# A change to a kernel

A Trainium2 kernel in raw Bass. Each change is traced through the code before it is run; then its result is given, and at the end why.

## The inputs

From the reference program:

~~~python
D_MODEL = 1024
BATCH = 1
SEQ = 256
DEPTH = 1
DEC_BATCH = 8
DEC_SEQ = 4
PAST_LEN = 2048
PAGE_SIZE = 128
D_CONV = D_MODEL // 2
CONV_WIDTH = 31
CONV_BUF = CONV_WIDTH - 1
D_POOL = D_MODEL // 2
POOL_WINDOWS = (2, 4, 8, 16)
N_POOL_GROUPS = len(POOL_WINDOWS)
POOL_GROUP_IN = D_POOL // N_POOL_GROUPS
POOL_GROUP_OUT = D_MODEL // N_POOL_GROUPS
POOL_BUF = max(POOL_WINDOWS) - 1
IN_COLS = 2 * D_CONV + D_POOL + 2 * D_MODEL
N_EXPERTS = 32
TOP_K = 4
D_EXPERT = D_MODEL
SWIGLU_LIMIT = 7.0
SWIGLU_ALPHA = 1.702
MOE_BLOCK = 128
N_MOD = 6
EPS = 1e-6
kernel_name = "gated_conv_pool_moe_decoder_step"
_drawn_inputs = setup_inputs
def setup_inputs(seed: int = 0) -> dict:
    key = jax.random.key(seed)
    ks = jax.random.split(key, 32)
    f32 = jnp.float32
    nrm = lambda k, shape, s: jax.random.normal(k, shape, f32) * s
    D = D_MODEL
    return {
        "x_prompt": nrm(ks[0], (BATCH, SEQ, D), 1.0),
        "x_sample": nrm(ks[1], (DEC_BATCH, DEC_SEQ, D), 1.0),
        "state_conv": nrm(ks[2], (DEPTH, DEC_BATCH, CONV_BUF, D_CONV), 0.5),
        "state_pool": nrm(ks[3], (DEPTH, DEC_BATCH, POOL_BUF, D_POOL), 1.0),
        "c_prompt": nrm(ks[4], (BATCH, D), 1.0),
        "c_sample": nrm(ks[5], (DEC_BATCH, D), 1.0),
        "w_ada": nrm(ks[6], (DEPTH, D, N_MOD * D), 0.5 * D ** -0.5),
        "b_ada": nrm(ks[7], (DEPTH, N_MOD * D), 0.02),
        "norm_mix": 1.0 + nrm(ks[8], (DEPTH, D), 0.05),
        "w_in": nrm(ks[9], (DEPTH, D, IN_COLS), D ** -0.5),
        "b_in": nrm(ks[10], (DEPTH, IN_COLS), 0.02),
        "conv_w": nrm(ks[11], (DEPTH, CONV_WIDTH, D_CONV), CONV_WIDTH ** -0.5),
        "conv_b": nrm(ks[12], (DEPTH, D_CONV), 0.02),
        "conv_ln_g": 1.0 + nrm(ks[13], (DEPTH, D_CONV), 0.05),
        "conv_ln_b": nrm(ks[14], (DEPTH, D_CONV), 0.02),
        "w_conv_out": nrm(ks[15], (DEPTH, D_CONV, D), D_CONV ** -0.5),
        "w_pool": nrm(ks[16], (DEPTH, N_POOL_GROUPS, POOL_GROUP_IN, POOL_GROUP_OUT), POOL_GROUP_IN ** -0.5),
        "pool_scale": 1.0 + nrm(ks[17], (DEPTH, D), 0.1),
        "w_out": nrm(ks[18], (DEPTH, D, D), D ** -0.5),
        "norm_ffn": 1.0 + nrm(ks[19], (DEPTH, D), 0.05),
        "w_router": nrm(ks[20], (DEPTH, D, N_EXPERTS), D ** -0.5),
        "b_router": nrm(ks[21], (DEPTH, N_EXPERTS), 0.01),
        "w_up": nrm(ks[22], (DEPTH, N_EXPERTS, D, 2 * D_EXPERT), D ** -0.5),
        "b_up": nrm(ks[23], (DEPTH, N_EXPERTS, 2 * D_EXPERT), 0.02),
        "w_down": nrm(ks[24], (DEPTH, N_EXPERTS, D_EXPERT, D), D_EXPERT ** -0.5),
        "b_down": nrm(ks[25], (DEPTH, N_EXPERTS, D), 0.02),
        "norm_final": 1.0 + nrm(ks[26], (D,), 0.05),
    }
def setup_inputs(seed=0):
    import zlib
    import numpy as np
    out = dict(_drawn_inputs(seed))
    spreads = {}
    factors = {'b_in': 2.886,
     'conv_b': 5.084,
     'conv_ln_g': 6.036,
     'conv_ln_b': 25.654,
     'b_router': 18.731,
     'b_up': 8.0,
     'b_down': 22.66,
     'pool_scale': 3.464}
    for name, (base, spread) in spreads.items():
        noise = np.random.default_rng([zlib.crc32(name.encode()), seed]).standard_normal(out[name].shape)
        drawn = base * np.exp(spread * noise) if base else spread * noise
        out[name] = __import__('jax').numpy.asarray(drawn.astype(out[name].dtype))
    for name, factor in factors.items():
        out[name] = (out[name] * factor).astype(out[name].dtype)
    return out
~~~

## The kernel

This version passes the check below. Parts that the changes do not touch are left out, as marked.

~~~python
from contextlib import ExitStack
import concourse.bass as bass
from concourse import mybir
P = 128
F32 = mybir.dt.float32
I32 = mybir.dt.int32
ALU = mybir.AluOpType
ACT = mybir.ActivationFunctionType
AX = mybir.AxisListType
D = 1024
KT = D // P
SEQ = 256
DEC_B, DEC_T = 8, 4
DEC = DEC_B * DEC_T
NT = SEQ + DEC
SEQS = 1 + DEC_B
TOK_TILES = [(0, P), (P, P), (2 * P, NT - 2 * P)]
NJ = len(TOK_TILES)
DC = D // 2
CT_ = DC // P
TAPS = 31
CBUF = TAPS - 1
WINDOWS = (2, 4, 8, 16)
PBUF = max(WINDOWS) - 1
NE = 32
TOPK = 4
LIMIT = 7.0
ALPHA = 1.702
EPS = 1e-6
SLOTS = 128
WIDTHS = (32, 64)
QW = WIDTHS[0]
NQ = SLOTS // QW
PASSES = (NT + SLOTS - 1) // SLOTS
RING = 6
COLS = 512
BANK = 512
MIXER_CHUNKS = ([("ada", i) for i in range(4)] + [("in", i) for i in range(7)] +
                [("ada", 4), ("ada", 5), ("conv_out", 0), ("ada", 6), ("ada", 7),
                 ("out", 0), ("out", 1)] + [("ada", i) for i in range(8, 12)])
NMIX = len(MIXER_CHUNKS)
MIX_AT = {c: i for i, c in enumerate(MIXER_CHUNKS)}
EXPERT_CHUNKS = 6
VEC_ROWS = {}
_at = 0
for _name, _n in (("b_ada", 48), ("b_in", 28), ("norm_mix", 8), ("norm_ffn", 8), ("norm_final", 8),
                  ("pool_scale", 8), ("conv_b", 4), ("conv_ln_g", 4), ("conv_ln_b", 4)):
    VEC_ROWS[_name] = (_at, _n)
    _at += _n
NVEC = _at
PF_W = (PBUF + SEQ) + DEC_B * (PBUF + DEC_T)
UF_W = (CBUF + SEQ) + DEC_B * (CBUF + DEC_T)
def build(nc, x_prompt, x_sample, state_conv, state_pool, c_prompt, c_sample, w_ada, b_ada, norm_mix,
# ... lines 54 to 56 left out
    with ExitStack() as ctx:
        def sb(name, shape, dt=F32):
            return ctx.enter_context(nc.sbuf_tensor(name, shape, dt))
        def sem(name):
            return ctx.enter_context(nc.semaphore(name))
        ring = sb("ring", [P, RING, KT * COLS])
        vec = sb("vec", [P, P])
        taps = sb("taps", [P, CT_, TAPS])
        rows = sb("rows", [P, NJ, D])
        wrouter = sb("wrouter", [P, KT, NE])
        wpool = sb("wpool", [P, CT_, 2 * P])
        xT = sb("xT", [P, KT, NT])
        hT = sb("hT", [P, KT, NT])
        sq = sb("sq", [P, KT, NT])
        uv = sb("uv", [P, KT, NT])
        sg = sb("sg", [P, 2 * KT * NT])
        ufull = sb("ufull", [P, CT_ * UF_W])
        pf = sb("pf", [P, CT_ * PF_W])
        pa = sb("pa", [P, CT_ * PF_W])
        pb = sb("pb", [P, CT_ * PF_W])
        modT = sb("modT", [P, 6 * KT, SEQS])
        silc = sb("silc", [P, KT, SEQS])
        rtab = sb("rtab", [P, NQ, NJ, NE + 1])
        sel = sb("sel", [P, SLOTS])
        ident = sb("ident", [P, P])
# ... lines 82 to 89 left out
        brout = sb("brout", [P, NE])
# ... lines 91 to 93 left out
        rankm = sb("rankm", [P, NJ, NE + 1])
        cntf = sb("cntf", [1, NE + 3])
        cnti = sb("cnti", [1, NE + 3], I32)
        tap_rows = pa[0:TAPS, 0:DC]
        vec_rows = pb[:, 0:P]
        bdown = wpool[0:NE, :, :].rearrange("p g n -> p (g n)")
        wT = pa[0:NE, 0:NT]
        lg, mask, eq, cum = (ufull[:, a:a + NJ * NE].rearrange("p (j e) -> p j e", e=NE)
                             for a in range(2 * NJ * SLOTS + NT, 2 * NJ * SLOTS + NT + 4 * NJ * NE, NJ * NE))
        a = 2 * NJ * SLOTS + NT + 4 * NJ * NE
        starts = ufull[:, a:a + NQ * NE].rearrange("p (q e) -> p q e", e=NE)
        sconv_rows = sg[0:120, 2 * D:2 * D + 2 * DC].rearrange("p (j d) -> p j d", j=2)
        c_rows = sg[0:SEQS, 3 * D:4 * D]
        spool_rows = sg[0:120, 4 * D:4 * D + DC]
        sgT = sg[:, :].rearrange("p (t n) -> p t n", n=NT)
        hgT = sg[:, 0:KT * SLOTS].rearrange("p (k s) -> p k s", s=SLOTS)
        oT = sg[:, KT * SLOTS:2 * KT * SLOTS].rearrange("p (h n) -> p h n", h=2)
        otok = sg[:, 2 * KT * SLOTS:3 * KT * SLOTS].rearrange("p (h n) -> p h n", h=2)
        yrow = sg[:, 3 * KT * SLOTS:4 * KT * SLOTS]
        bup = hT[:, :, :].rearrange("p k n -> p (k n)")[:, 0:2 * D]
        hot = ufull[:, 0:NJ * SLOTS].rearrange("p (j s) -> p j s", s=SLOTS)
        hotw = ufull[:, NJ * SLOTS:2 * NJ * SLOTS].rearrange("p (j s) -> p j s", s=SLOTS)
        comb = ufull[:, 2 * NJ * SLOTS:2 * NJ * SLOTS + NT]
        glu = pf[:, 0:2 * BANK].rearrange("p (h n) -> p h n", h=2)
        sig = pa[:, 0:2 * BANK].rearrange("p (h n) -> p h n", h=2)
        lin = pb[:, 0:2 * BANK].rearrange("p (h n) -> p h n", h=2)
        uf = ufull[:, :].rearrange("p (c n) -> p c n", c=CT_)
        uf_p = uf[:, :, 0:CBUF + SEQ]
        uf_s = uf[:, :, CBUF + SEQ:UF_W].rearrange("p c (s t) -> p c s t", s=DEC_B)
# ... lines 123 to 133 left out
        def vcol(name, i):
            return vec[:, VEC_ROWS[name][0] + i:VEC_ROWS[name][0] + i + 1]
        def vcols(name):
            a, n = VEC_ROWS[name]
            return vec[:, a:a + n]
        def decoded(ap):
            return ap[:, :, SEQ:NT].rearrange("p k (s t) -> p k s t", t=DEC_T)
        ps = ctx.enter_context(nc.psum_tensor("ps", [P, 8, BANK], F32))
        ld_vec = sem("ld_vec")
        ld_x = sem("ld_x")
        ld_c = sem("ld_c")
        ld_taps = sem("ld_taps")
        ld_state = sem("ld_state")
        ld_bup = sem("ld_bup")
        bup_clear = sem("bup_clear")
        sel_ready = sem("sel_ready")
        ld_late = sem("ld_late")
        ld_bdown = sem("ld_bdown")
        landed = [sem(f"landed{i}") for i in range(RING)]
        chunk_used = sem("chunk_used")
        consts = sem("consts")
        zeroed = sem("zeroed")
# ... lines 156 to 171 left out
        pooled = sem("pooled")
# ... lines 173 to 183 left out
        m_ready = sem("m_ready")
# ... lines 185 to 205 left out
        hot_ready = sem("hot_ready")
        hotw_ready = sem("hotw_ready")
        gathered = sem("gathered")
        hg_out = sem("hg_out")
        glu_out = sem("glu_out")
        sig_out = sem("sig_out")
        lin_clip = sem("lin_clip")
        gs_out = sem("gs_out")
        o_ready = sem("o_ready")
        y_out = sem("y_out")
# ... lines 216 to 218 left out
        added = sem("added")
        comb_turned = sem("comb_turned")
# ... lines 221 to 233 left out
        UP_BANKS = (0, 1, 2, 0, 1, 2)
        HG_BANK = 3
        T_BANK = 5
        BD_BANKS = (0, 1, 2, 7)
        SUM_ORDER = (0, 2, 1, 3, 4, 6, 5, 7)
        GAT = NE + 1
        block = ctx.enter_context(nc.Block())
        @block.sync
        def _(sp):
            def source(kind, i):
                cols = slice(i * COLS, (i + 1) * COLS)
                if kind == "conv_out":
                    return w_conv_out[0].rearrange("(k p) n -> p k n", p=P)
                w = {"ada": w_ada, "in": w_in, "out": w_out}[kind]
                return w[0].rearrange("(k p) n -> p k n", p=P)[:, :, cols]
            for c, (kind, i) in enumerate(MIXER_CHUNKS):
                if c >= RING:
                    sp.wait_ge(chunk_used, c - RING + 1)
                src = source(kind, i)
                dst = ring[:, c % RING, :].rearrange("p (k n) -> p k n", k=src.shape[1])
                sp.dma_start(dst, src).then_inc(landed[c % RING], 16)
            up = w_up[0].rearrange("e (k p) n -> e p k n", p=P)
            down = w_down[0].rearrange("e (k p) n -> e p k n", p=P)
            def expert_weights(n, e):
                for j, (w, col) in enumerate(((up, 0), (up, D), (up, COLS), (up, D + COLS),
                                              (down, 0), (down, COLS))):
                    c = NMIX + j
                    sp.wait_ge(chunk_used, n * EXPERT_CHUNKS + (c - RING + 1))
                    dst = ring[:, c % RING, :].rearrange("p (k n) -> p k n", k=KT)
                    sp.dma_start(dst, w[e, :, :, col:col + COLS]).then_inc(landed[c % RING], 16)
            with sp.Fori(0, NE) as e:
                expert_weights(e, e)
            sp.wait_ge(rank_ready, 1)
            most = sp.value_load(cnti[0:1, NE + 2:NE + 3], min_val=0, max_val=NT)
            with sp.If(most > SLOTS):
                with sp.Fori(1, PASSES) as p:
                    with sp.Fori(0, NE) as e:
                        expert_weights(p * NE + e, e)
            sp.wait_ge(fin_out, 2)
            sp.dma_start(y_prompt[0, 0:P, :], rows[:, 0, :]).then_inc(y_sent, 16)
            sp.wait_ge(fin_out, 4)
            sp.dma_start(y_prompt[0, P:2 * P, :], rows[:, 1, :]).then_inc(y_sent, 16)
            sp.wait_ge(fin_out, 6)
            sp.dma_start(y_sample.rearrange("b t d -> (b t) d"), rows[0:DEC, 2, :]).then_inc(y_sent, 16)
            sp.wait_ge(y_sent, 3 * 16)
            sp.wait_ge(st_sent, 16 * (2 + 2 * DEC_B))
        @block.gpsimd
        def _(pool):
            pool.memset(ident[:, :], 0.0).then_inc(zeroed, 1)
            pool.memset(upper[:, :], 0.0).then_inc(zeroed, 1)
            pool.memset(ones[:, :], 1.0).then_inc(consts, 1)
            pool.memset(avg[:, 0, :], 1.0 / D).then_inc(consts, 1)
            pool.memset(avg[:, 1, :], 1.0 / DC).then_inc(consts, 1)
            pool.memset(epsc[:, :], EPS).then_inc(consts, 1)
            pool.wait_ge(zeroed, 2)
            pool.affine_select(out=ident[:, :], in_=ident[:, :], compare_op=ALU.not_equal, fill=1.0,
                               base=0, pattern=[[-1, P]], channel_multiplier=1).then_inc(consts, 1)
            pool.affine_select(out=upper[:, :], in_=upper[:, :], compare_op=ALU.is_ge, fill=1.0,
                               base=0, pattern=[[-1, P]], channel_multiplier=1).then_inc(consts, 1)
            pool.dma_start(new_conv_sample[0, :, 0:CBUF - DEC_T, :],
                           state_conv[0, :, DEC_T:CBUF, :]).then_inc(old_sent, 16)
            pool.dma_start(new_pool_sample[0, :, 0:PBUF - DEC_T, :],
                           state_pool[0, :, DEC_T:PBUF, :]).then_inc(old_sent, 16)
            pool.iota(iota[:, :], pattern=[[1, SLOTS]], base=0, channel_multiplier=0,
                      allow_small_or_imprecise_dtypes=True).then_inc(consts, 1)
            pool.iota(icnt[:, :, :], pattern=[[0, CT_], [1, 16]], base=1, channel_multiplier=0,
                      allow_small_or_imprecise_dtypes=True).then_inc(pool_done, 1)
            pool.wait_ge(pool_done, 1)
            for g, w in enumerate(WINDOWS):
                pool.tensor_scalar(icnt[:, g, :], icnt[:, g, :], float(w), None, ALU.min)\
                    .then_inc(consts, 1)
            (f_p, f_s), (a_p, a_s), (b_p, b_s) = pool_bufs
            pool.memset(f_p[:, :, 0:PBUF], 0.0).then_inc(pool_step, 1)
            pool.wait_ge(z_out, 3 * CT_)
            pool.wait_ge(turn_out, 16)
            pool.tensor_copy(f_p[:, :, PBUF:PBUF + SEQ], upT[:, :, 0:SEQ]).then_inc(pool_step, 1)
            for g in range(CT_):
                pool.tensor_copy(f_s[:, g, :, PBUF:PBUF + DEC_T],
                                 upT[:, g, SEQ:NT].rearrange("p (s t) -> p s t", t=DEC_T))\
                    .then_inc(pool_step, 1)
            pool.wait_ge(pool_step, 2 + CT_)
            src, dst = (f_p, f_s), (a_p, a_s)
            for g, w in enumerate(WINDOWS):
                lag, first = w // 2, w - 1
                pool.tensor_tensor(dst[0][:, g:, first:], src[0][:, g:, first:],
                                   src[0][:, g:, first - lag:PBUF + SEQ - lag], ALU.add)\
                    .then_inc(pool_step, 1)
                for q in range(g, CT_):
                    pool.tensor_tensor(dst[1][:, q, :, first:], src[1][:, q, :, first:],
                                       src[1][:, q, :, first - lag:PBUF + DEC_T - lag], ALU.add)\
                        .then_inc(pool_step, 1)
                pool.wait_ge(pool_step, 2 + CT_ + (g + 1) + sum(CT_ - q for q in range(g + 1)))
                src, dst = dst, ((b_p, b_s) if g % 2 == 0 else (a_p, a_s))
            pool.wait_ge(old_sent, 32)
            pool.wait_ge(yp_done, KT)
            pool.dma_start(bdown, b_down[0]).then_inc(ld_bdown, 16)
            pool.wait_ge(h2_turned, 2 * NJ)
            pool.memset(bup, 0.0).then_inc(bup_clear, 1)
            pool.wait_ge(bup_clear, 1)
            pool.dma_start(bup[0:NE, :], b_up[0]).then_inc(ld_bup, 16)
        @block.scalar
        def _(act):
            act.dma_start(rows[:, 0:2, :], x_prompt[0].rearrange("(j p) d -> p j d", p=P)).then_inc(ld_x, 16)
            act.dma_start(rows[0:DEC, 2, :], x_sample.rearrange("b t d -> (b t) d")).then_inc(ld_x, 16)
            act.dma_start(c_rows[0:1, :], c_prompt).then_inc(ld_c, 16)
            act.dma_start(c_rows[1:SEQS, :], c_sample).then_inc(ld_c, 16)
            for name, ap in (("b_ada", b_ada[0]), ("b_in", b_in[0]), ("norm_mix", norm_mix[0]),
                             ("norm_ffn", norm_ffn[0]), ("norm_final", norm_final),
                             ("pool_scale", pool_scale[0]), ("conv_b", conv_b[0]),
                             ("conv_ln_g", conv_ln_g[0]), ("conv_ln_b", conv_ln_b[0])):
                a, n = VEC_ROWS[name]
                act.dma_start(vec_rows[a:a + n, :], ap.rearrange("(r p) -> r p", p=P)).then_inc(ld_vec, 16)
            act.dma_start(tap_rows[:, :], conv_w[0]).then_inc(ld_taps, 16)
            act.dma_start(sconv_rows, state_conv[0].rearrange("s t d -> (s t) d")
                          .rearrange("(j p) d -> p j d", j=2)).then_inc(ld_state, 16)
            act.dma_start(spool_rows, state_pool[0].rearrange("s t d -> (s t) d")).then_inc(ld_state, 16)
            act.dma_start(wpool[:, :, :], w_pool[0].rearrange("g p n -> p g n")).then_inc(ld_late, 16)
            act.dma_start(wrouter[:, :, :], w_router[0].rearrange("(k p) n -> p k n", p=P)).then_inc(ld_late, 16)
            act.dma_start(brout[:, :], b_router.broadcast_to([P, NE])).then_inc(ld_late, 16)
            act.wait_ge(ld_c, 32)
            act.activation(sq[0:SEQS, 0:4, 0:256], c_rows.rearrange("p (k n) -> p k n", k=4),
                           ACT.Sigmoid).then_inc(silu_c, 1)
            for k in range(KT):
                act.wait_ge(turn_out, k + 2)
                if k == 0:
                    act.wait_ge(silu_c, 2)
                act.activation(sq[:, k, :], xT[:, k, :], ACT.Square).then_inc(sq1, 1)
            act.wait_ge(stat1, 1)
            act.wait_ge(consts, 4)
            act.activation(rms[:, :], ps[:, 1, 0:NT], ACT.Sqrt, bias=epsc[:, :]).then_inc(rms1, 1)
            for t in range(28):
# ... lines 365 to 368 left out
                elif t < 2 * CT_:
                    act.activation(gateT[:, t - CT_, :], src, ACT.Sigmoid, bias=bias).then_inc(z_out, 1)
                elif t < 3 * CT_:
                    act.activation(upT[:, t - 2 * CT_, :], src, ACT.Identity, bias=bias).then_inc(z_out, 1)
                else:
                    act.activation(sgT[:, t - 3 * CT_, :], src, ACT.Sigmoid, bias=bias).then_inc(z_out, 1)
            for i in range(4):
                n = (CBUF, DEC, PBUF, DEC)[i]
# ... lines 377 to 390 left out
            for c in range(CT_):
                act.wait_ge(ln_ready, c + 1)
                act.activation(gateT[:, c, :], vT[:, c, :], ACT.Sigmoid).then_inc(ln_sig, 1)
            for k in range(KT):
                act.wait_ge(x2_out, k + 1)
                act.activation(sq[:, k, :], xT[:, k, :], ACT.Square).then_inc(sq2, 1)
            act.wait_ge(stat2, 1)
            act.activation(rms[:, :], ps[:, 4, 0:NT], ACT.Sqrt, bias=epsc[:, :]).then_inc(rms2, 1)
# ... lines 399 to 410 left out
            def gather_out(g):
                act.wait_ge(gathered, g)
                act.copy(hgT, ps[:, HG_BANK:HG_BANK + 2, :]
                         .rearrange("p b (k s) -> p (b k) s", s=SLOTS)).then_inc(hg_out, 1)
            def expert_pass(n0, p):
                gather_out(p * GAT + 1)
                with act.Fori(0, NE) as e:
                    n = n0 + e
                    for h in range(2):
                        act.wait_ge(glu_out, 2 * n + h + 1)
                        act.activation(sig[:, h, :], glu[:, h, :], ACT.Sigmoid, scale=ALPHA)\
                            .then_inc(sig_out, 1)
                    gather_out(p * GAT + e + 2)
                    for h in range(2):
                        act.wait_ge(o_turned, 2 * n + h + 1)
                        act.copy(oT[:, h, :], ps[:, T_BANK + h, :]).then_inc(oT_out, 1)
                    for h in range(2):
                        act.wait_ge(chunk_used, NMIX + n * EXPERT_CHUNKS + 5 + h)
                        act.copy(yrow[:, h * BANK:(h + 1) * BANK], ps[:, UP_BANKS[4 + h], :])\
                            .then_inc(y_out, 1)
            expert_pass(0, 0)
            most = act.value_load(cnti[0:1, NE + 2:NE + 3], min_val=0, max_val=NT)
# ... lines 433 to 435 left out
            for k in range(KT):
                act.wait_ge(x3_out, k + 1)
                act.activation(sq[:, k, :], xT[:, k, :], ACT.Square).then_inc(sq3, 1)
            act.wait_ge(stat3, 1)
            act.activation(rms[:, :], ps[:, 0, 0:NT], ACT.Sqrt, bias=epsc[:, :]).then_inc(rms3, 1)
# ... lines 441 to 447 left out
        def _(dve):
            step = [0]
            def link(ins):
                step[0] += 1
                ins.then_inc(dve_done, 1)
                dve.wait_ge(dve_done, step[0])
            V = nc.vector
            V.memset(uf_p[:, :, 0:CBUF], 0.0).then_inc(dve_done, 1)
# ... lines 456 to 484 left out
            def mod_out(first, last, bank, at):
                a = VEC_ROWS["b_ada"][0]
                n = last - first
                link(V.tensor_tensor(modT[:, first:last, :],
                                     ps[:, bank, at:at + n * SEQS].rearrange("p (k s) -> p k s", s=SEQS),
                                     vec[:, a + first:a + last].unsqueeze(2).to_broadcast([P, n, SEQS]), ALU.add))
            def gain(sc, norm):
                part = modT[:, sc * KT:(sc + 1) * KT, :]
                link(V.tensor_scalar(part, part, 1.0, None, ALU.add))
                link(V.tensor_tensor(part, part, vcols(norm).unsqueeze(2).to_broadcast([P, KT, SEQS]), ALU.mult))
            def per_seq(i):
                return modT[:, i * KT:(i + 1) * KT, 1:SEQS].unsqueeze(3).to_broadcast([P, KT, DEC_B, DEC_T])
# ... lines 497 to 528 left out
                            V.tensor_scalar(out, hist, tap, vcol("conv_b", c), ALU.mult, ALU.add)\
# ... lines 530 to 557 left out
                V.tensor_scalar(vT[:, c, :], vT[:, c, :], vcol("conv_ln_g", c), vcol("conv_ln_b", c),
                                ALU.mult, ALU.add).then_inc(ln_ready, 1)
# ... lines 560 to 636 left out
            link(V.tensor_reduce(cntf[:, NE + 2:NE + 3], cntf[:, 1:NE + 1], AX.X, ALU.max))
            V.tensor_copy(cnti[:, :], cntf[:, :]).then_inc(rank_ready, 1)
            counts = ps[:, 6, NJ * NE:(NJ + 1) * NE]
            link(V.tensor_scalar(starts[:, 1, :], counts, WIDTHS[0] + 0.5, float(QW), ALU.is_gt, ALU.mult))
# ... lines 641 to 648 left out
            dve.wait_ge(wT_turned, 1)
            V.tensor_copy(wT[:, :], ps[0:NE, 5, 0:NT]).then_inc(wT_out, 1)
            dve.wait_ge(wT_out, 1)
            V.memset(ps[:, T_BANK:T_BANK + 2, :], 0.0).then_inc(turn_clear, 1)
            dve.wait_ge(bd_out, KT)
            V.memset(ps[:, 0:3, :], 0.0).then_inc(added, 1)
            V.memset(yrow, 0.0).then_inc(y_out, 1)
            def hot_for(e):
                for j in range(NJ):
                    ins = V.tensor_scalar(hot[:, j, :], iota[:, :], rankm[:, j, bass.ds(e, 1)], None,
                                          ALU.is_equal)
                ins.then_inc(hot_ready, 1)
            def sel_for(e):
                V.tensor_scalar(sel[:, :], ones[:, :], ident[:, bass.ds(e, 1)], None, ALU.mult)\
                    .then_inc(sel_ready, 1)
            def expert_pass(n0, p):
                dve.wait_ge(pass_ready, p + 1)
# ... lines 666 to 668 left out
                with dve.Fori(0, NE) as e:
                    n = n0 + e
                    dve.wait_ge(gathered, p * GAT + e + 1)
                    hot_for(e + 1)
                    for j in range(NJ):
                        for q in range(NQ):
                            ins = V.tensor_scalar(hotw[:, j, q * QW:(q + 1) * QW], iota[:, 0:QW],
                                                  rtab[:, q, j, bass.ds(e, 1)],
                                                  wgt[:, j, bass.ds(e, 1)], ALU.is_equal, ALU.mult)
                    ins.then_inc(hotw_ready, 1)
                    for h in range(2):
                        dve.wait_ge(chunk_used, NMIX + n * EXPERT_CHUNKS + 2 * h + 1)
                        V.tensor_scalar(glu[:, h, :], ps[:, UP_BANKS[2 * h], :], LIMIT, None, ALU.min)\
                            .then_inc(glu_out, 1)
                        dve.wait_ge(chunk_used, NMIX + n * EXPERT_CHUNKS + 2 * h + 2)
                        V.tensor_scalar(lin[:, h, :], ps[:, UP_BANKS[2 * h + 1], :], LIMIT, -LIMIT,
                                        ALU.min, ALU.max).then_inc(lin_clip, 1)
                        dve.wait_ge(sig_out, 2 * n + h + 1)
                        dve.wait_ge(glu_out, 2 * n + h + 1)
                        V.tensor_tensor(glu[:, h, :], glu[:, h, :], sig[:, h, :], ALU.mult)\
                            .then_inc(gs_out, 1)
                        dve.wait_ge(lin_clip, 2 * n + h + 1)
                        dve.wait_ge(gs_out, 2 * n + h + 1)
                        V.scalar_tensor_tensor(out=otok[:, h, :], in0=lin[:, h, :], scalar=1.0,
                                               in1=glu[:, h, :], op0=ALU.add, op1=ALU.mult)\
                            .then_inc(o_ready, 1)
                    sel_for(e + 1)
                    add_results(p * GAT + e)
                    dve.wait_ge(comb_turned, n + 1)
                    V.tensor_copy(comb, ps[:, T_BANK + 2, 0:NT]).then_inc(comb_out, 1)
                add_results(p * GAT + NE)
            def add_results(r):
                for i, k in enumerate(SUM_ORDER):
                    dve.wait_ge(combined, KT * r + i + 1)
                    dve.wait_ge(added, KT * r + 1)
                    V.tensor_tensor(accT[:, k, :], accT[:, k, :], ps[:, T_BANK + i % 3, 0:NT], ALU.add)\
                        .then_inc(added, 1)
            V.memset(need[:, :], 0.0).then_inc(pass_ready, 1)
            expert_pass(0, 0)
            dve.wait_ge(added, KT * GAT + 1)
            most = dve.value_load(cnti[0:1, NE + 2:NE + 3], min_val=0, max_val=NT)
            with dve.If(most > SLOTS):
                with dve.Fori(1, PASSES) as p:
                    dve.wait_ge(hotw_ready, p * NE)
                    dve.wait_ge(hot_ready, p * GAT)
                    V.tensor_scalar(rankm[:, :, :], rankm[:, :, :], float(-SLOTS), None, ALU.add)\
                        .then_inc(rank_ready, 1)
# ... lines 716 to 719 left out
                    expert_pass(p * NE, p)
                    dve.wait_ge(added, (p + 1) * (KT * GAT) + 1)
            for t in range(KT):
                residual(t, (accT[:, t, 0:SEQ],
# ... lines 724 to 728 left out
                V.scalar_tensor_tensor(out=hT[:, t, :], in0=xT[:, t, :], scalar=vcol("norm_final", t),
                                       in1=rstd[:, :], op0=ALU.mult, op1=ALU.mult).then_inc(yn, 1)
        @block.tensor
        def _(pe):
            def chunk(c, k):
                return ring[:, c % RING, :].rearrange("p (k n) -> p k n", k=k)
            def chunk_landed(c):
                pe.wait_ge(landed[c % RING], 16 * (c // RING + 1))
            pe.wait_ge(consts, 6)
            for g in range(16):
# ... lines 739 to 769 left out
            def channel_sums(bank, src, weight, tiles, ready, done):
                for k in range(tiles):
                    if ready is not None:
                        pe.wait_ge(ready, k + 1)
                    ins = pe.matmul(ps[:, bank, 0:NT], avg[:, weight, :], src[:, k, :],
                                    start=(k == 0), stop=(k == tiles - 1))
                ins.then_inc(done, 1)
# ... lines 777 to 899 left out
            def by_width(count, emit):
                with pe.If(count > WIDTHS[1]):
                    emit(SLOTS)
                with pe.Else():
                    with pe.If(count > WIDTHS[0]):
                        emit(WIDTHS[1])
                    with pe.Else():
                        emit(WIDTHS[0])
            def gather():
                for k in range(KT):
                    for j, (_, n) in enumerate(TOK_TILES):
                        at = (k % 4) * SLOTS
                        ins = pe.matmul(ps[:, HG_BANK + k // 4, at:at + SLOTS], rows[0:n, j, k * P:(k + 1) * P],
                                        hot[0:n, j, :], start=(j == 0), stop=(j == NJ - 1))
                ins.then_inc(gathered, 1)
            def tile_of(m, width):
                blocks = 4 * width // SLOTS
                return m // blocks, m % blocks
            def products(j, width, tokens, bias_at=None):
                w = chunk(NMIX + j, KT)
                tiles = SLOTS // width
                cols = COLS // tiles
                for k in range(KT):
                    for a in range(tiles):
                        ins = pe.matmul(ps[a * width:(a + 1) * width, UP_BANKS[j], 0:cols], tokens(k),
                                        w[:, k, a * cols:(a + 1) * cols],
                                        start=(k == 0), stop=(k == KT - 1 and bias_at is None))
                if bias_at is not None:
                    for a in range(tiles):
                        at = bias_at + a * cols
                        ins = pe.matmul(ps[a * width:(a + 1) * width, UP_BANKS[j], 0:cols],
                                        sel[:, 0:width], bup[:, at:at + cols], start=False, stop=True)
                ins.then_inc(chunk_used, 1)
            def expert_chunk_landed(n, j):
                c = NMIX + j
                pe.wait_ge(landed[c % RING], n * 16 + 16 * (c // RING + 1))
            def up(n, width):
                for j, at in enumerate((0, D, COLS, D + COLS)):
                    expert_chunk_landed(n, j)
                    if j == 3:
                        pe.wait_ge(glu_out, 2 * n + 1)
                    products(j, width, lambda k: hgT[:, k, 0:width], at)
            def turn_o(n, r, width):
                pe.wait_ge(added, KT * r + 9)
                for h in range(2):
                    pe.wait_ge(o_ready, 2 * n + h + 1)
                    for b in range(4 * width // SLOTS):
                        ins = pe.transpose(ps[:, T_BANK + h, b * P:(b + 1) * P],
                                           otok[:, h, b * P:(b + 1) * P], ident[:, :])
                    ins.then_inc(o_turned, 1)
            def down(n, width):
                def tokens(k):
                    a, b = tile_of(k % 4, width)
                    return oT[:, k // 4, b * P + a * width:b * P + (a + 1) * width]
                pe.wait_ge(oT_out, 2 * n + 2)
                for j in (4, 5):
                    expert_chunk_landed(n, j)
                    products(j, width, tokens)
            def combine(r, c, width):
                pe.wait_ge(comb_out, c)
                for i, k in enumerate(SUM_ORDER):
                    if i >= 3:
                        pe.wait_ge(added, KT * r + i - 1)
                    a, b = tile_of(k % 4, width)
                    at = (k // 4) * BANK + b * P
                    part = slice(a * width, (a + 1) * width)
                    pe.matmul(ps[:, T_BANK + i % 3, 0:NT], yrow[part, at:at + P], comb[part, :],
                              start=True, stop=True).then_inc(combined, 1)
            def expert_pass(n0, p, fixed):
                def sized(count, emit):
                    if fixed:
                        emit(SLOTS)
                    else:
                        by_width(count, emit)
                pe.wait_ge(hot_ready, p * GAT + 1)
                gather()
                with pe.Fori(0, NE) as e:
                    n = n0 + e
                    last = this = None
                    if not fixed:
                        last = pe.value_load(cnti[0:1, bass.ds(e, 1)], min_val=0, max_val=NT)
                        this = pe.value_load(cnti[0:1, bass.ds(e + 1, 1)], min_val=0, max_val=NT)
                    pe.wait_ge(hg_out, p * GAT + e + 1)
                    pe.wait_ge(sel_ready, p * GAT + e + 1)
                    pe.wait_ge(y_out, 2 * n + 1)
                    sized(this, lambda width: up(n, width))
                    pe.wait_ge(hot_ready, p * GAT + e + 2)
                    gather()
                    sized(last, lambda width: combine(p * GAT + e, p * GAT + e + 1, width))
                    pe.wait_ge(hotw_ready, n + 1)
                    pe.wait_ge(added, KT * (p * GAT + e) + 7)
                    for j, (t0, nt) in enumerate(TOK_TILES):
                        ins = pe.transpose(ps[:, T_BANK + 2, t0:t0 + nt], hotw[0:nt, j, :], ident[0:nt, 0:nt])
                    ins.then_inc(comb_turned, 1)
                    sized(this, lambda width: (turn_o(n, p * GAT + e, width), down(n, width)))
                pe.wait_ge(y_out, 2 * n0 + 2 * NE + 1)
                last = None if fixed else pe.value_load(cnti[0:1, NE:NE + 1], min_val=0, max_val=NT)
                sized(last, lambda width: combine(p * GAT + NE, p * GAT + NE + 1, width))
            pe.wait_ge(ld_bup, 16)
            pe.wait_ge(turn_clear, 1)
            pe.wait_ge(added, 1)
            expert_pass(0, 0, False)
            most = pe.value_load(cnti[0:1, NE + 2:NE + 3], min_val=0, max_val=NT)
# ... lines 1003 to 1013 left out
_INS = ['x_prompt', 'x_sample', 'state_conv', 'state_pool', 'c_prompt', 'c_sample', 'w_ada', 'b_ada',
# ... lines 1015 to 1017 left out
_OUTS = [(1, SEQ, D), (DEC_B, DEC_T, D), (1, 1, CBUF, DC), (1, 1, PBUF, DC),
         (1, DEC_B, CBUF, DC), (1, DEC_B, PBUF, DC)]
def kernel(**inputs):
# ... lines 1021 to 1025 left out
    for name in _INS:
        a = np.ascontiguousarray(inputs[name])
        arrays[f"in_{name}_dram"] = a
        args.append(nc.dram_tensor(f"in_{name}_dram", a.shape, mybir.dt.from_np(a.dtype),
                                   kind="ExternalInput").ap())
    for i, shape in enumerate(_OUTS):
        args.append(nc.dram_tensor(f"out_{i}_dram", shape, F32, kind="ExternalOutput").ap())
# ... lines 1033 to 1036 left out
~~~

## The check

Each version is built for the chip and then run in the instruction-level simulator with its race detector on. The run must end, and the outputs must be finite and agree with the reference within bounds. A version can fail by a data race, a semaphore race, a deadlock, NaN or inf, wrong values, a read of memory that it has not written, or a refusal by the build. The simulator fills memory that was never written with NaN and refuses most reads of bytes that still belong to an earlier tile.

## Change 1, to the kernel above

~~~diff
--- before.py
+++ after.py
@@ -41,6 +41,12 @@
 NMIX = len(MIXER_CHUNKS)
 MIX_AT = {c: i for i, c in enumerate(MIXER_CHUNKS)}
 EXPERT_CHUNKS = 6
+EXPERT_RING = (6, 7) + tuple((NMIX - RING + i) % RING for i in range(RING))
+NRING = len(EXPERT_RING)
+UNROLL = 4
+TURNS = UNROLL * EXPERT_CHUNKS // NRING
+assert TURNS * NRING == UNROLL * EXPERT_CHUNKS and NE % UNROLL == 0
+MIXER_USES = [len(range(s, NMIX, RING)) if s < RING else 0 for s in range(NRING)]
 VEC_ROWS = {}
 _at = 0
 for _name, _n in (("b_ada", 48), ("b_in", 28), ("norm_mix", 8), ("norm_ffn", 8), ("norm_final", 8),
@@ -71,9 +77,7 @@
         uv = sb("uv", [P, KT, NT])
         sg = sb("sg", [P, 2 * KT * NT])
         ufull = sb("ufull", [P, CT_ * UF_W])
-        pf = sb("pf", [P, CT_ * PF_W])
-        pa = sb("pa", [P, CT_ * PF_W])
-        pb = sb("pb", [P, CT_ * PF_W])
+        pbuf = sb("pbuf", [P, 3 * CT_ * PF_W])
         modT = sb("modT", [P, 6 * KT, SEQS])
         silc = sb("silc", [P, KT, SEQS])
         rtab = sb("rtab", [P, NQ, NJ, NE + 1])
@@ -94,10 +98,12 @@
         rankm = sb("rankm", [P, NJ, NE + 1])
         cntf = sb("cntf", [1, NE + 3])
         cnti = sb("cnti", [1, NE + 3], I32)
+        pf, pa, pb = (pbuf[:, i * CT_ * PF_W:(i + 1) * CT_ * PF_W] for i in range(3))
+        sqf = sq[:, :, :].rearrange("p k n -> p (k n)")
         tap_rows = pa[0:TAPS, 0:DC]
         vec_rows = pb[:, 0:P]
         bdown = wpool[0:NE, :, :].rearrange("p g n -> p (g n)")
-        wT = pa[0:NE, 0:NT]
+        wT = sqf[0:NE, 0:NT]
         lg, mask, eq, cum = (ufull[:, a:a + NJ * NE].rearrange("p (j e) -> p j e", e=NE)
                              for a in range(2 * NJ * SLOTS + NT, 2 * NJ * SLOTS + NT + 4 * NJ * NE, NJ * NE))
         a = 2 * NJ * SLOTS + NT + 4 * NJ * NE
@@ -106,17 +112,19 @@
         c_rows = sg[0:SEQS, 3 * D:4 * D]
         spool_rows = sg[0:120, 4 * D:4 * D + DC]
         sgT = sg[:, :].rearrange("p (t n) -> p t n", n=NT)
-        hgT = sg[:, 0:KT * SLOTS].rearrange("p (k s) -> p k s", s=SLOTS)
-        oT = sg[:, KT * SLOTS:2 * KT * SLOTS].rearrange("p (h n) -> p h n", h=2)
-        otok = sg[:, 2 * KT * SLOTS:3 * KT * SLOTS].rearrange("p (h n) -> p h n", h=2)
-        yrow = sg[:, 3 * KT * SLOTS:4 * KT * SLOTS]
-        bup = hT[:, :, :].rearrange("p k n -> p (k n)")[:, 0:2 * D]
+        SLOT = KT * COLS
+        slots = [ring[:, s, :] for s in range(RING)] + [pbuf[:, 0:SLOT], sg[:, 0:SLOT]]
+        hgT = sqf[:, 0:KT * SLOTS].rearrange("p (k s) -> p k s", s=SLOTS)
+        yrow = sqf[:, KT * SLOTS:2 * KT * SLOTS]
         hot = ufull[:, 0:NJ * SLOTS].rearrange("p (j s) -> p j s", s=SLOTS)
         hotw = ufull[:, NJ * SLOTS:2 * NJ * SLOTS].rearrange("p (j s) -> p j s", s=SLOTS)
         comb = ufull[:, 2 * NJ * SLOTS:2 * NJ * SLOTS + NT]
-        glu = pf[:, 0:2 * BANK].rearrange("p (h n) -> p h n", h=2)
-        sig = pa[:, 0:2 * BANK].rearrange("p (h n) -> p h n", h=2)
-        lin = pb[:, 0:2 * BANK].rearrange("p (h n) -> p h n", h=2)
+        a = 2 * NJ * SLOTS + NT
+        oT = ufull[:, a:a + KT * SLOTS].rearrange("p (h n) -> p h n", h=2)
+        bup = hT[:, :, :].rearrange("p k n -> p (k n)")[:, 0:2 * D]
+        glu = sg[:, SLOT:SLOT + BANK]
+        sig = pbuf[:, SLOT:SLOT + BANK]
+        otok = wpool[:, :, :].rearrange("p g n -> p (g n)").rearrange("p (h n) -> p h n", h=2)
         uf = ufull[:, :].rearrange("p (c n) -> p c n", c=CT_)
         uf_p = uf[:, :, 0:CBUF + SEQ]
         uf_s = uf[:, :, CBUF + SEQ:UF_W].rearrange("p c (s t) -> p c s t", s=DEC_B)
@@ -149,7 +157,7 @@
         sel_ready = sem("sel_ready")
         ld_late = sem("ld_late")
         ld_bdown = sem("ld_bdown")
-        landed = [sem(f"landed{i}") for i in range(RING)]
+        landed = [sem(f"landed{i}") for i in range(NRING)]
         chunk_used = sem("chunk_used")
         consts = sem("consts")
         zeroed = sem("zeroed")
@@ -240,13 +248,33 @@
         block = ctx.enter_context(nc.Block())
         @block.sync
         def _(sp):
+            def late_loads():
+                sp.dma_start(tap_rows[:, :], conv_w[0]).then_inc(ld_taps, 16)
+                sp.dma_start(sconv_rows, state_conv[0].rearrange("s t d -> (s t) d")
+                              .rearrange("(j p) d -> p j d", j=2)).then_inc(ld_state, 16)
+                sp.dma_start(spool_rows, state_pool[0].rearrange("s t d -> (s t) d")).then_inc(ld_state, 16)
+                sp.dma_start(wpool[:, :, :], w_pool[0].rearrange("g p n -> p g n")).then_inc(ld_late, 16)
+                sp.dma_start(wrouter[:, :, :], w_router[0].rearrange("(k p) n -> p k n", p=P)).then_inc(ld_late, 16)
+                sp.dma_start(brout[:, :], b_router.broadcast_to([P, NE])).then_inc(ld_late, 16)
             def source(kind, i):
                 cols = slice(i * COLS, (i + 1) * COLS)
                 if kind == "conv_out":
                     return w_conv_out[0].rearrange("(k p) n -> p k n", p=P)
                 w = {"ada": w_ada, "in": w_in, "out": w_out}[kind]
                 return w[0].rearrange("(k p) n -> p k n", p=P)[:, :, cols]
+            sp.dma_start(rows[:, 0:2, :], x_prompt[0].rearrange("(j p) d -> p j d", p=P)).then_inc(ld_x, 16)
+            sp.dma_start(rows[0:DEC, 2, :], x_sample.rearrange("b t d -> (b t) d")).then_inc(ld_x, 16)
+            sp.dma_start(c_rows[0:1, :], c_prompt).then_inc(ld_c, 16)
+            sp.dma_start(c_rows[1:SEQS, :], c_sample).then_inc(ld_c, 16)
+            for name, ap in (("b_ada", b_ada[0]), ("b_in", b_in[0]), ("norm_mix", norm_mix[0]),
+                             ("norm_ffn", norm_ffn[0]), ("norm_final", norm_final),
+                             ("pool_scale", pool_scale[0]), ("conv_b", conv_b[0]),
+                             ("conv_ln_g", conv_ln_g[0]), ("conv_ln_b", conv_ln_b[0])):
+                a, n = VEC_ROWS[name]
+                sp.dma_start(vec_rows[a:a + n, :], ap.rearrange("(r p) -> r p", p=P)).then_inc(ld_vec, 16)
             for c, (kind, i) in enumerate(MIXER_CHUNKS):
+                if c == 5:
+                    late_loads()
                 if c >= RING:
                     sp.wait_ge(chunk_used, c - RING + 1)
                 src = source(kind, i)
@@ -254,21 +282,26 @@
                 sp.dma_start(dst, src).then_inc(landed[c % RING], 16)
             up = w_up[0].rearrange("e (k p) n -> e p k n", p=P)
             down = w_down[0].rearrange("e (k p) n -> e p k n", p=P)
-            def expert_weights(n, e):
-                for j, (w, col) in enumerate(((up, 0), (up, D), (up, COLS), (up, D + COLS),
-                                              (down, 0), (down, COLS))):
-                    c = NMIX + j
-                    sp.wait_ge(chunk_used, n * EXPERT_CHUNKS + (c - RING + 1))
-                    dst = ring[:, c % RING, :].rearrange("p (k n) -> p k n", k=KT)
-                    sp.dma_start(dst, w[e, :, :, col:col + COLS]).then_inc(landed[c % RING], 16)
-            with sp.Fori(0, NE) as e:
-                expert_weights(e, e)
+            parts = ((up, 0), (up, D), (up, COLS), (up, D + COLS), (down, 0), (down, COLS))
+            def expert_weights(n0, step):
+                for u in range(UNROLL):
+                    e = step * UNROLL + u
+                    for j, (w, col) in enumerate(parts):
+                        i = u * EXPERT_CHUNKS + j
+                        slot = EXPERT_RING[i % NRING]
+                        sp.wait_ge(chunk_used, (n0 + step * UNROLL) * EXPERT_CHUNKS + (NMIX + i - NRING + 1))
+                        sp.dma_start(slots[slot].rearrange("p (k n) -> p k n", k=KT),
+                                     w[e, :, :, col:col + COLS]).then_inc(landed[slot], 16)
+            sp.wait_ge(pooled, 4 * CT_)
+            sp.wait_ge(m_ready, KT)
+            with sp.Fori(0, NE // UNROLL) as step:
+                expert_weights(0, step)
             sp.wait_ge(rank_ready, 1)
             most = sp.value_load(cnti[0:1, NE + 2:NE + 3], min_val=0, max_val=NT)
             with sp.If(most > SLOTS):
                 with sp.Fori(1, PASSES) as p:
-                    with sp.Fori(0, NE) as e:
-                        expert_weights(p * NE + e, e)
+                    with sp.Fori(0, NE // UNROLL) as step:
+                        expert_weights(p * NE, step)
             sp.wait_ge(fin_out, 2)
             sp.dma_start(y_prompt[0, 0:P, :], rows[:, 0, :]).then_inc(y_sent, 16)
             sp.wait_ge(fin_out, 4)
@@ -333,23 +366,6 @@
             pool.dma_start(bup[0:NE, :], b_up[0]).then_inc(ld_bup, 16)
         @block.scalar
         def _(act):
-            act.dma_start(rows[:, 0:2, :], x_prompt[0].rearrange("(j p) d -> p j d", p=P)).then_inc(ld_x, 16)
-            act.dma_start(rows[0:DEC, 2, :], x_sample.rearrange("b t d -> (b t) d")).then_inc(ld_x, 16)
-            act.dma_start(c_rows[0:1, :], c_prompt).then_inc(ld_c, 16)
-            act.dma_start(c_rows[1:SEQS, :], c_sample).then_inc(ld_c, 16)
-            for name, ap in (("b_ada", b_ada[0]), ("b_in", b_in[0]), ("norm_mix", norm_mix[0]),
-                             ("norm_ffn", norm_ffn[0]), ("norm_final", norm_final),
-                             ("pool_scale", pool_scale[0]), ("conv_b", conv_b[0]),
-                             ("conv_ln_g", conv_ln_g[0]), ("conv_ln_b", conv_ln_b[0])):
-                a, n = VEC_ROWS[name]
-                act.dma_start(vec_rows[a:a + n, :], ap.rearrange("(r p) -> r p", p=P)).then_inc(ld_vec, 16)
-            act.dma_start(tap_rows[:, :], conv_w[0]).then_inc(ld_taps, 16)
-            act.dma_start(sconv_rows, state_conv[0].rearrange("s t d -> (s t) d")
-                          .rearrange("(j p) d -> p j d", j=2)).then_inc(ld_state, 16)
-            act.dma_start(spool_rows, state_pool[0].rearrange("s t d -> (s t) d")).then_inc(ld_state, 16)
-            act.dma_start(wpool[:, :, :], w_pool[0].rearrange("g p n -> p g n")).then_inc(ld_late, 16)
-            act.dma_start(wrouter[:, :, :], w_router[0].rearrange("(k p) n -> p k n", p=P)).then_inc(ld_late, 16)
-            act.dma_start(brout[:, :], b_router.broadcast_to([P, NE])).then_inc(ld_late, 16)
             act.wait_ge(ld_c, 32)
             act.activation(sq[0:SEQS, 0:4, 0:256], c_rows.rearrange("p (k n) -> p k n", k=4),
                            ACT.Sigmoid).then_inc(silu_c, 1)
@@ -418,7 +434,7 @@
                     n = n0 + e
                     for h in range(2):
                         act.wait_ge(glu_out, 2 * n + h + 1)
-                        act.activation(sig[:, h, :], glu[:, h, :], ACT.Sigmoid, scale=ALPHA)\
+                        act.activation(sig, glu, ACT.Sigmoid, scale=ALPHA)\
                             .then_inc(sig_out, 1)
                     gather_out(p * GAT + e + 2)
                     for h in range(2):
@@ -678,19 +694,21 @@
                     ins.then_inc(hotw_ready, 1)
                     for h in range(2):
                         dve.wait_ge(chunk_used, NMIX + n * EXPERT_CHUNKS + 2 * h + 1)
-                        V.tensor_scalar(glu[:, h, :], ps[:, UP_BANKS[2 * h], :], LIMIT, None, ALU.min)\
+                        if h == 1:
+                            dve.wait_ge(o_ready, 2 * n + 1)
+                        V.tensor_scalar(glu, ps[:, UP_BANKS[2 * h], :], LIMIT, None, ALU.min)\
                             .then_inc(glu_out, 1)
                         dve.wait_ge(chunk_used, NMIX + n * EXPERT_CHUNKS + 2 * h + 2)
-                        V.tensor_scalar(lin[:, h, :], ps[:, UP_BANKS[2 * h + 1], :], LIMIT, -LIMIT,
+                        V.tensor_scalar(otok[:, h, :], ps[:, UP_BANKS[2 * h + 1], :], LIMIT, -LIMIT,
                                         ALU.min, ALU.max).then_inc(lin_clip, 1)
                         dve.wait_ge(sig_out, 2 * n + h + 1)
                         dve.wait_ge(glu_out, 2 * n + h + 1)
-                        V.tensor_tensor(glu[:, h, :], glu[:, h, :], sig[:, h, :], ALU.mult)\
+                        V.tensor_tensor(glu, glu, sig, ALU.mult)\
                             .then_inc(gs_out, 1)
                         dve.wait_ge(lin_clip, 2 * n + h + 1)
                         dve.wait_ge(gs_out, 2 * n + h + 1)
-                        V.scalar_tensor_tensor(out=otok[:, h, :], in0=lin[:, h, :], scalar=1.0,
-                                               in1=glu[:, h, :], op0=ALU.add, op1=ALU.mult)\
+                        V.scalar_tensor_tensor(out=otok[:, h, :], in0=otok[:, h, :], scalar=1.0,
+                                               in1=glu, op0=ALU.add, op1=ALU.mult)\
                             .then_inc(o_ready, 1)
                     sel_for(e + 1)
                     add_results(p * GAT + e)
@@ -915,8 +933,9 @@
             def tile_of(m, width):
                 blocks = 4 * width // SLOTS
                 return m // blocks, m % blocks
-            def products(j, width, tokens, bias_at=None):
-                w = chunk(NMIX + j, KT)
+            def products(u, j, width, tokens, bias_at=None):
+                slot = EXPERT_RING[(u * EXPERT_CHUNKS + j) % NRING]
+                w = slots[slot].rearrange("p (k n) -> p k n", k=KT)
                 tiles = SLOTS // width
                 cols = COLS // tiles
                 for k in range(KT):
@@ -930,15 +949,16 @@
                         ins = pe.matmul(ps[a * width:(a + 1) * width, UP_BANKS[j], 0:cols],
                                         sel[:, 0:width], bup[:, at:at + cols], start=False, stop=True)
                 ins.then_inc(chunk_used, 1)
-            def expert_chunk_landed(n, j):
-                c = NMIX + j
-                pe.wait_ge(landed[c % RING], n * 16 + 16 * (c // RING + 1))
-            def up(n, width):
+            def expert_chunk_landed(turn, u, j):
+                i = u * EXPERT_CHUNKS + j
+                slot = EXPERT_RING[i % NRING]
+                pe.wait_ge(landed[slot], turn * 16 + 16 * (MIXER_USES[slot] + i // NRING + 1))
+            def up(n, turn, u, width):
                 for j, at in enumerate((0, D, COLS, D + COLS)):
-                    expert_chunk_landed(n, j)
+                    expert_chunk_landed(turn, u, j)
                     if j == 3:
                         pe.wait_ge(glu_out, 2 * n + 1)
-                    products(j, width, lambda k: hgT[:, k, 0:width], at)
+                    products(u, j, width, lambda k: hgT[:, k, 0:width], at)
             def turn_o(n, r, width):
                 pe.wait_ge(added, KT * r + 9)
                 for h in range(2):
@@ -947,14 +967,14 @@
                         ins = pe.transpose(ps[:, T_BANK + h, b * P:(b + 1) * P],
                                            otok[:, h, b * P:(b + 1) * P], ident[:, :])
                     ins.then_inc(o_turned, 1)
-            def down(n, width):
+            def down(n, turn, u, width):
                 def tokens(k):
                     a, b = tile_of(k % 4, width)
                     return oT[:, k // 4, b * P + a * width:b * P + (a + 1) * width]
                 pe.wait_ge(oT_out, 2 * n + 2)
                 for j in (4, 5):
-                    expert_chunk_landed(n, j)
-                    products(j, width, tokens)
+                    expert_chunk_landed(turn, u, j)
+                    products(u, j, width, tokens)
             def combine(r, c, width):
                 pe.wait_ge(comb_out, c)
                 for i, k in enumerate(SUM_ORDER):
@@ -973,25 +993,28 @@
                         by_width(count, emit)
                 pe.wait_ge(hot_ready, p * GAT + 1)
                 gather()
-                with pe.Fori(0, NE) as e:
-                    n = n0 + e
-                    last = this = None
-                    if not fixed:
-                        last = pe.value_load(cnti[0:1, bass.ds(e, 1)], min_val=0, max_val=NT)
-                        this = pe.value_load(cnti[0:1, bass.ds(e + 1, 1)], min_val=0, max_val=NT)
-                    pe.wait_ge(hg_out, p * GAT + e + 1)
-                    pe.wait_ge(sel_ready, p * GAT + e + 1)
-                    pe.wait_ge(y_out, 2 * n + 1)
-                    sized(this, lambda width: up(n, width))
-                    pe.wait_ge(hot_ready, p * GAT + e + 2)
-                    gather()
-                    sized(last, lambda width: combine(p * GAT + e, p * GAT + e + 1, width))
-                    pe.wait_ge(hotw_ready, n + 1)
-                    pe.wait_ge(added, KT * (p * GAT + e) + 7)
-                    for j, (t0, nt) in enumerate(TOK_TILES):
-                        ins = pe.transpose(ps[:, T_BANK + 2, t0:t0 + nt], hotw[0:nt, j, :], ident[0:nt, 0:nt])
-                    ins.then_inc(comb_turned, 1)
-                    sized(this, lambda width: (turn_o(n, p * GAT + e, width), down(n, width)))
+                with pe.Fori(0, NE // UNROLL) as step:
+                    turn = p * (NE * EXPERT_CHUNKS // NRING) + step * TURNS
+                    for u in range(UNROLL):
+                        e = step * UNROLL + u
+                        n = n0 + e
+                        last = this = None
+                        if not fixed:
+                            last = pe.value_load(cnti[0:1, bass.ds(e, 1)], min_val=0, max_val=NT)
+                            this = pe.value_load(cnti[0:1, bass.ds(e + 1, 1)], min_val=0, max_val=NT)
+                        pe.wait_ge(hg_out, p * GAT + e + 1)
+                        pe.wait_ge(sel_ready, p * GAT + e + 1)
+                        pe.wait_ge(y_out, 2 * n + 1)
+                        sized(this, lambda width: up(n, turn, u, width))
+                        pe.wait_ge(hot_ready, p * GAT + e + 2)
+                        gather()
+                        sized(last, lambda width: combine(p * GAT + e, p * GAT + e + 1, width))
+                        pe.wait_ge(hotw_ready, n + 1)
+                        pe.wait_ge(added, KT * (p * GAT + e) + 7)
+                        for j, (t0, nt) in enumerate(TOK_TILES):
+                            ins = pe.transpose(ps[:, T_BANK + 2, t0:t0 + nt], hotw[0:nt, j, :], ident[0:nt, 0:nt])
+                        ins.then_inc(comb_turned, 1)
+                        sized(this, lambda width: (turn_o(n, p * GAT + e, width), down(n, turn, u, width)))
                 pe.wait_ge(y_out, 2 * n0 + 2 * NE + 1)
                 last = None if fixed else pe.value_load(cnti[0:1, NE:NE + 1], min_val=0, max_val=NT)
                 sized(last, lambda width: combine(p * GAT + NE, p * GAT + NE + 1, width))
~~~

### Trace

1. Inventory of the diff, in order.
 - Constants: `EXPERT_RING`, `NRING`, `UNROLL`, `TURNS`, `MIXER_USES`.
 - `pf`, `pa`, `pb` become thirds of `pbuf`; `wT` moves from `pa` to `sqf`.
 - `slots` adds `pbuf[:, 0:SLOT]` and `sg[:, 0:SLOT]`. `hgT` and `yrow` move to `sq`, `oT` to `ufull`, `otok` to `wpool`; `glu` and `sig` become single buffers, `lin` goes.
 - `landed` has NRING semaphores.
 - SP takes over ACT's start loads, with `late_loads` at c == 5; expert loads are unrolled by 4 behind `pooled` and `m_ready`.
 - ACT: one `sig`. DVE: in-place `otok`, plus an `o_ready` wait.

2. Constants. NMIX = 4+7+2+1+2+2+4 = 22. (16+i)%6 gives 4,5,0,1,2,3, so `EXPERT_RING` = (6,7,4,5,0,1,2,3) and NRING = 8. TURNS = 24/8 = 3, and 3*8 = 24 satisfies the assert. `MIXER_USES`: slots 0 to 3 have 4, slots 4 and 5 have 3, slots 6 and 7 have 0.

3. Extents in floats. PF_W = 271+152 = 423, each third is 1692, and `pbuf` is 5076, the same total as before. Slot 6 is 0:4096 and `sig` 4096:4608, inside. `sg` is 4608: slot 7 is 0:4096, `glu` 4096:4608, exactly the end. `sq` is 2304: `hgT` 0:1024, `yrow` 1024:2048. `ufull` is 4*558 = 2232: `hot` 0:384, `hotw` to 768, `comb` to 1056, `oT` to 2080. `wpool` is 1024, as `otok` needs. Tensor bytes do not grow.

4. Is a ring slot reloaded too early? The SP wait is `chunk_used` >= 6*(n0+4*step) + 15 + i. Step 0: i=2 goes to slot 4, last mixer chunk 16, needs 17, waits 17. i=4 goes to slot 0, chunk 18, waits 19. i=7 goes to slot 3, chunk 21, waits 22. i=8 reuses slot 6 from i=0, needs 23, waits 23. Step 1, i=0: the slot was used by i=16 of step 0, which ends at 22+17 = 39; the wait is 24+15 = 39. Step 7, i=23: 168+38 = 206, and its predecessor i=15 ends at 22+168+16 = 206. Exact.

5. Landing counts. PE waits `turn*16 + 16*(MIXER_USES[slot] + i//8 + 1)`. Step 0: slot 6, i=0 waits 16; slot 4, i=2 waits 64 after three mixer loads; slot 0, i=4 waits 80 after four. Step 3, slot 6, i=8: turn 9, 144+32 = 176, the eleventh load. Step 7, i=23: turn 21, slot 3, 336+16*(4+2+1) = 448 = 16*28, the 28th load (4+24). Pass p adds 24 turns = 192/8. The Trainium skill's DMA page warns about two in-flight DMAs sharing a semaphore; each slot has its own, and reload follows use, so that hazard is absent.

6. Can the first DMA into slot 6 hit live pooling data? SP waits `pooled` >= 16 and `m_ready` >= 8. The incrementing lines are left out; the 16 are named 4*CT_, and the last window group cannot be consumed before Pool's final steps. `tap_rows` and `vec_rows` lie there too, but Pool waits `turn_out` 16 before its own writes over them. `wT`, formerly in `pa`, would have been live later; it has left. Nothing printed touches `pf`, `pa` or `pb` afterwards.

7. Slot 7 covers `sgT` tiles 0 to 13 and part of 14. These gates are made at t >= 12 and feed the mix; `m_ready` KT stands for all eight mixed tiles. The state rows and `c_rows` there are older than `sgT`. Can those two SP waits deadlock? They come after all 22 mixer loads are issued, so the producers have their weights; the chain is not circular.

8. `sq` reuse. `wT` (0:288) is written by DVE after `wT_turned`; PE's sums over the second squares precede that in PE's program order, and the TensorE page says matmuls complete in program order. `yrow` is zeroed after `bd_out` KT. ACT first writes `hgT` after `gathered` 1, issued by PE after the `bdown` products that read `wT`. At the end ACT writes `sq` after `x3_out`; the last `combine` readers are behind `added`. The 33rd `hg_out` is awaited by nobody in pass 0. Is that ACT copy ordered with the final Square? Later `yrow` copies are in the same strict FIFO, and their `y_out` 65 gates PE's last combine, so it is done. Where `accT` lives is among the left-out lines (123 to 133), so its overlap with `sq` cannot be judged.

9. `oT` over `lg`, `mask`, `eq`, `cum` and `starts` (1056:1568). ACT first writes it after `o_turned` 1, which depends on DVE's `o_ready`, long after the routing. A later pass could need `starts` only in left-out lines 716 to 719; with 288 tokens * 4 / 32 = 36 per expert on average, a count above 128 is improbable.

10. `otok` over `wpool`: `bdown` occupies it until the bias products; DVE waits `bd_out` KT before its expert pass. The pool weights are finished at `yp_done`, before `bdown` loads. No later reader appears.

11. Single `glu` and `sig`, n=0. h=0: DVE writes `glu` (`glu_out` 1), ACT writes `sig` (`sig_out` 1), DVE multiplies, then scales into `otok` 0 (`o_ready` 1). h=1: DVE waits `o_ready` 1, so the last reader of `glu` is done, and then writes `glu`; ACT waits `glu_out` 2, so `sig` was already consumed. The in-place `otok` reads wait `lin_clip` and `gs_out`. At n=1, `chunk_used` 29 implies PE finished down(0), hence both transposes of `otok` and `o_ready` 2. Middle and last trips repeat this. The new `o_ready` wait is met by DVE's own earlier instruction, so no cycle.

12. PSUM banks and thresholds are unchanged: `up` still waits `glu_out` 2n+1 before bank 0 is reused at j=3, and `e = step * UNROLL + u` gives 0 to 31 once each, with the `n`-based waits on `glu_out`, `o_ready`, `oT_out`, `y_out` and `hotw_ready` intact. The lambdas run at once, so `u` is right. `hgT` is rewritten only after `gather`, issued after `up`.

13. Moved loads: SP has no wait before c=6, and `late_loads` falls at c=5. Every consumer waits, directly or through another engine's wait, on `ld_*` semaphores whose increments are unchanged in number. ACT keeps its `ld_c` 32 wait.

14. Weighing: no printed access is unordered. The riskiest is the weight DMA into `pbuf` and `sg`, closed by `sp.wait_ge(pooled, 4 * CT_)` and `sp.wait_ge(m_ready, KT)`; the residual doubt is the unseen use of `sq`. The forecast is a pass.

Verdict before the run: it passes the check (chance of passing: 82 in 100).

### Result

The version passed the check.

## Why change 1 passed

A near version failed with a data race:

~~~text
RaceCondition: Single-core race (core 0)
WRITE(sg) without proper synchronization with prior op READ(sg) which is DVE instruction #457, but this WRITE is only synchronized with DVE instructions through #456.
Prior Instruction I-1882 : DVE TensorScalarPtr wait:S[gs_out]>=R[DVE_tmp_1875] out=[dt.float32@wpool_set:[[1024, 128], [1, 512]]] in=[dt.float32@wpool_set:[[1024, 128], [1, 512]], 1, dt.float32@sg_set+4096:[[4608, 128], [1, 512]]] op0=AluOpType.add reverse0=False op1=AluOpType.mult reverse1=False apply_transpose=False is_tensor_scalar_addr=False is_scalar_tensor_tensor=True is_tensor_tensor_scan=False negate_second_output=False  update:S[o_ready]++1
[cut]
~~~

From that version to this one:

~~~diff
--- before.py
+++ after.py
@@ -695,4 +695,6 @@
                     for h in range(2):
                         dve.wait_ge(chunk_used, NMIX + n * EXPERT_CHUNKS + 2 * h + 1)
+                        if h == 1:
+                            dve.wait_ge(o_ready, 2 * n + 1)
                         V.tensor_scalar(glu, ps[:, UP_BANKS[2 * h], :], LIMIT, None, ALU.min)\
                             .then_inc(glu_out, 1)
~~~

The delicate place is the single `glu`. The older kernel wrote `glu[:, h, :]`, so the h = 1 clamp and the h = 0 product used different halves. Now both halves share `sg[:, SLOT:SLOT + BANK]`. The h = 0 `V.scalar_tensor_tensor(...)` reads `glu` as `in1`, and the h = 1 `V.tensor_scalar(glu, ...)` overwrites it.

`dve.wait_ge(o_ready, 2 * n + 1)` under `if h == 1` orders the two. At n = 0 it waits for 1, the increment of that very reader. For the next expert's h = 0 write, `chunk_used` 29 suffices: PE reaches it after `turn_o` has waited for `o_ready` 2.

The near version lacks only these two lines. Its message names the prior read as the DVE instruction that waits on `gs_out`, reads `sg_set+4096` and updates `o_ready`: this is the `scalar_tensor_tensor`. The cut message omits the writer, but it is likely the h = 1 clamp. It was synchronized through #456, likely the multiply behind `gs_out`, and not #457.

The deciding rule comes from the message: two DVE instructions on the same bytes, at least one of them a write, need a wait or an explicit drain between them, program order being insufficient for the checker. The VectorE page measures only a stale read after a write; for a write after a read on the chip it does not say, and that is not run.

The trace in hindsight. The forecast was right. Step 11 decided it: it traced the shared `glu` through `o_ready` 1 at h = 1 and `chunk_used` 29 at the next expert. The near run confirms that the h = 1 wait carries weight. The recount agrees: slot wait 15 + i, 206 at the last load, 448 = 16*28 landings, and 5076, 4608 and 2080 floats. Step 6 inferred the meaning of `pooled` from its count, step 7 that of `m_ready`, and step 8 left `accT` open; their lines are left out. The pass settles these for the simulated run. Step 9 argued that a count above 128 is improbable; the result does not show whether the later-pass branch ran.

To carry over. When per-half buffers are merged into one, find the last reader of the first half and check that the next write comes behind a wait or an explicit drain that covers that reader, such as a wait on its own semaphore, even when both instructions are on VectorE; a wait on an earlier step such as `gs_out` does not cover it.
